# A change to a kernel

A Trainium2 kernel in Tile for eight cores. Each change is traced through the code before it is run; then its result is given, and at the end why.

## The inputs

From the reference program:

~~~python
D_MODEL = 2048
BATCH = 1
SEQ = 256
DEPTH = 1
CHUNK = 64
EPS = 1e-6
PLE_DIM = 256
POOL_WINDOWS = (2, 4, 8, 16)
POOL_WIDTH = D_MODEL // 2
POOL_GROUP_DIM = POOL_WIDTH // len(POOL_WINDOWS)
SGU_BLOCK = 128
SGU_GROUPS = 8
SGU_WIDTH = D_MODEL // 2
SGU_GROUP_DIM = SGU_WIDTH // SGU_GROUPS
N_IN = POOL_WIDTH + 2 * SGU_WIDTH
N_EXPERT_GROUPS = 4
EXPERTS_PER_GROUP = 8
N_EXPERTS = N_EXPERT_GROUPS * EXPERTS_PER_GROUP
TOP_K_EXPERT = 2
D_EXPERT = D_MODEL // 4
MOE_BLOCK_ROWS = 256
kernel_name = "hybrid_pool_sgu_hmoe_block"
~~~

The reference program's inputs, by name, type and shape, before any split over the cores:

~~~text
x: bfloat16 [1, 256, 2048]
p: bfloat16 [1, 1, 256, 256]
g_mix: bfloat16 [1, 2048]
w_in: bfloat16 [1, 2048, 3072]
w_pool: bfloat16 [1, 4, 256, 256]
pool_scale: bfloat16 [1, 1024]
w_branch_a: bfloat16 [1, 1024, 2048]
sgu_ln_g: bfloat16 [1, 1024]
sgu_ln_b: bfloat16 [1, 1024]
w_spatial: bfloat16 [1, 8, 128, 128]
b_spatial: bfloat16 [1, 8, 128]
w_branch_b: bfloat16 [1, 1024, 2048]
w_merge_gate: bfloat16 [1, 2048, 4096]
b_merge_gate: bfloat16 [1, 4096]
w_out: bfloat16 [1, 2048, 2048]
g_ffn: bfloat16 [1, 2048]
w_router_group: bfloat16 [1, 2048, 4]
b_router_group: bfloat16 [1, 4]
w_router_expert: bfloat16 [1, 4, 2048, 8]
b_router_expert: bfloat16 [1, 4, 8]
w_exp_gate: bfloat16 [1, 32, 2048, 512]
w_exp_up: bfloat16 [1, 32, 2048, 512]
w_exp_down: bfloat16 [1, 32, 512, 2048]
g_ple: bfloat16 [1, 2048]
w_ple_gate: bfloat16 [1, 2048, 2048]
b_ple_gate: bfloat16 [1, 2048]
w_ple_up: bfloat16 [1, 256, 2048]
g_final: bfloat16 [2048]
~~~

## The kernel

This version passes the check below. Parts that the changes do not touch are left out, as marked.

~~~python
import numpy as np
import concourse.bass as bass
from concourse import mybir
from concourse.masks import make_identity
BF = mybir.dt.bfloat16
FH = mybir.dt.float16
F32 = mybir.dt.float32
U32 = mybir.dt.uint32
ACT = mybir.ActivationFunctionType
OP = mybir.AluOpType
AX = mybir.AxisListType
ALL = ("core_a", "core_b", "hbm")
GROUPS = [list(range(8))]
D = 2048
EPS = 1e-6
SQD = float(D) ** 0.5
CAP = 64
COMPUTE = (mybir.EngineType.PE, mybir.EngineType.Activation, mybir.EngineType.DVE, mybir.EngineType.Pool)
CHUNKS = ((0, 512), (512, 512), (1024, 512), (1536, 256), (1792, 256))
def input_shard_spec():
    return {
        "w_branch_a": (None, None, ALL),
# ... lines 23 to 37 left out
    }
def _pool_tables():
    t = np.zeros((4, 256, 256), np.float32)
    for g, w in enumerate((2, 4, 8, 16)):
        for i in range(256):
            lo = max(0, i - w + 1)
            t[g, lo : i + 1, i] = 1.0 / min(i + 1, w)
            t[g, i, i] -= 1.0
    return t
def kernel(tc, ins, outs):
# ... lines 48 to 61 left out
    ):
        def ps(name, dt=F32):
            return psp.tile([128, 512 if dt == F32 else 1024], dt, name=name, tag="ps")
        mhalf = sb.tile([128, 2], F32, name="mhalf")
        nc.vector.memset(mhalf[:], -0.5)
        def rsqrt(dst, src, eps):
            w = dst.shape[1]
            nc.vector.tensor_scalar(dst, src, eps, None, OP.add)
            nc.gpsimd.tensor_tensor(dst, dst, mhalf[:, 0:w], OP.pow)
        pss = ps2.tile([128, 512], F32, name="pss")[:, 0:32]
        pz = [ps2.tile([128, 512], F32, name=f"pz{i}")[:, 0:256] for i in range(2)]
        def warm(n, after):
            for _ in range(n):
                tc.keep_in_program_order(
                    nc.tensor.matmul(pz[0], lhsT=after[:, 0:128], rhs=after, start=True, stop=True)
                )
        stA = sb.tile([128, 8, 4], F32, name="stA")
        agp = sb.tile([128, 8, 256], FH, name="agp", tag="c4", bufs=2)
        ags = sb.tile([128, 8, 256], FH, name="ags", tag="c4", bufs=2)
        awr = sb.tile([128, 8, 72], BF, name="awr")
        ax1 = sb.tile([128, 2, D], FH, name="ax1", tag="c8", bufs=2)
        agx = sb.tile([128, 8, 512], BF, name="agx", tag="c8", bufs=2)
        art = sb.tile([128, 2, 6], F32, name="art")
# ... lines 85 to 89 left out
        cc = front.__enter__()
        def gather(dst, src, sem, pat="R p f -> S p R f", **kw):
            inc = cc.remote_dma_broadcast_einops(dst, src, remote_sem=cc.sems[sem], repeat=pat, **kw)
            cc.wait_inc(cc.sems[sem], inc, acquire=[dst])
        def exchange(dst, src, sem, pat, **kw):
            inc = cc.remote_dma_broadcast_einops(dst, src, remote_sem=cc.sems[sem], rearrange=pat, **kw)
            cc.wait_inc(cc.sems[sem], inc, acquire=[dst])
        from concourse.mybir import DependencyClass, DependencyInfo, DependencyReason
        paced = []
        INFLIGHT = 4
        def load(dst, src, pace=True):
            d = nc.sync.dma_start(out=dst, in_=src)
            if pace:
                if len(paced) >= INFLIGHT:
                    tc.add_manual_dep(
                        d.ins,
                        paced[-INFLIGHT].ins.name,
                        DependencyInfo(DependencyClass.Sync, DependencyReason.DATA),
                        reason="bounded number of bulk loads in flight",
                    )
                paced.append(d)
            return d
        RING = 12
        def ring(name):
            return wp.tile([128, 16, 256], BF, name=name, tag="ring", bufs=RING)
        def pieces(dst, src, axis=1):
            n = dst.shape[axis] // 4
            for z in range(4):
                load(dst[:, z * n : z * n + n], src[:, z * n : z * n + n])
        rows = lambda ap: ap.rearrange("(r p) -> r p", p=128)
        vec = sb.tile([40, 128], BF, name="vec")
        nc.vector.memset(vec[:], 0.0)
        vg = sb.tile([32, 128], BF, name="vg")
        wsp = sb.tile([128, 128], BF, name="wsp")
# ... lines 124 to 131 left out
        xt = sb.tile([128, 2, D], BF, name="xt", tag="act8", bufs=2)
# ... lines 133 to 141 left out
        bt = sb.tile([128, 2, 256], FH, name="bt")
        xr = sb.tile([128, 512], BF, name="xr", tag="t1", bufs=4)
        wr = sb.tile([128, 2, 36], BF, name="wr")
        pt = sb.tile([128, 2, 256], BF, name="pt", tag="t1", bufs=4)
        wpu = sb.tile([128, 2, 256], BF, name="wpu", tag="t1", bufs=4)
        perm4 = sb.tile([128, 4], F32, name="perm4")
# ... lines 148 to 158 left out
            (vec[35:36, 4:36], ins["b_router_expert"][:, :, :].rearrange("a g e -> a (g e)")),
            (vg[0:16, :], rows(ins["g_ffn"][0])),
            (vg[16:32, :], rows(ins["g_ple"][0])),
            (wr[:, :, 0:4], ins["w_router_group"][0].rearrange("(m p) g -> p m g", p=128)),
        ]
        for m in range(2):
            small.append(
                (
                    wr[:, m, 4:36].rearrange("p (g e) -> p g e", g=4),
                    ins["w_router_expert"][0, :, m * 128 : (m + 1) * 128, :].rearrange("g p e -> p g e"),
                )
            )
        for j in range(4):
            small.append(
                (xr[j * 32 : (j + 1) * 32, :], ins["x"][0, bass.ds(pid_s * 32, 32), j * 512 : (j + 1) * 512])
            )
        small += [
            (perm4[:], sel_tab[:, :].rearrange("(c p) n -> p c n", p=128)[:, bass.ds(pid_s, 1)].squeeze(1)),
            (pt[:], ins["p"][0, 0].rearrange("(i p) n -> p i n", p=128)),
            (wpu[:], ins["w_ple_up"][0].rearrange("(k p) n -> p k n", p=128)),
        ]
        def some(n):
            for _ in range(min(n, len(small))):
                load(*small.pop(0), pace=False)
        some(3)
        wmg_d = ins["w_merge_gate"][0].rearrange("(j p) n -> p j n", p=128)
        wmg = [ring("wmg0"), ring("wmg1")]
        for q in range(2):
            for z in range(4):
                load(
                    wmg[q][:, z * 4 : z * 4 + 4, :],
                    wmg_d[:, z * 4 : z * 4 + 4, bass.ds(pid_s * 256 + 2048 * q, 256)],
                )
                some(1)
        wpl = sb.tile([128, 8, 256], BF, name="wpl")
        wab = ring("wab")
        wba, wbb = wab[:, 0:8, :], wab[:, 8:16, :]
        for dst, src in (
            (wpl[:], ins["w_pool"][0].rearrange("g (i p) n -> p (g i) n", p=128)),
            (wba, ins["w_branch_a"][0].rearrange("(k p) n -> p k n", p=128)),
            (wbb, ins["w_branch_b"][0].rearrange("(k p) n -> p k n", p=128)),
        ):
            for z in range(2):
                load(dst[:, z * 4 : z * 4 + 4], src[:, z * 4 : z * 4 + 4])
                some(1)
        wo = ring("wo")[:].rearrange("p a b -> p (a b)").rearrange("p (k n) -> p k n", n=D)
        for k in range(2):
            for z in range(2):
                load(
                    wo[:, k, z * 1024 : (z + 1) * 1024],
                    ins["w_out"][0, k * 128 : (k + 1) * 128, z * 1024 : (z + 1) * 1024],
                )
                some(1)
        some(9)
        wgd, wud, wdd = ins["w_exp_gate"][0], ins["w_exp_up"][0], ins["w_exp_down"][0]
        gu = [[[None] * 2 for _ in range(2)] for _ in range(4)]
        order = [
            (e, w, kh) for q in range(2) for kh in range(2) for w in range(2) for e in (2 * q, 2 * q + 1)
        ]
        def load_gu(e, w, kh):
            t = ring(f"gu{e}{w}{kh}")[:].rearrange("p a b -> p (a b)").rearrange("p (k n) -> p k n", n=512)
            pieces(t, (wgd, wud)[w][e, kh * 1024 : kh * 1024 + 1024].rearrange("(j p) n -> p j n", p=128))
            gu[e][w][kh] = t
        for o in order[:RING]:
            load_gu(*o)
        junkg = sb.tile([128, 2], F32, name="junkg")
        nc.scalar.activation(junkg[:], mhalf[:], ACT.Gelu_apprx_tanh)
        identf = sb.tile([128, 128], F32, name="identf")
        make_identity(nc, identf[:])
        ident = sb.tile([128, 128], BF, name="ident")
        nc.vector.tensor_copy(ident[:], identf[:])
        ones = sb.tile([128, 128], BF, name="ones")
        nc.vector.memset(ones[:], 1.0)
        onesf = sb.tile([128, 128], F32, name="onesf")
        nc.vector.memset(onesf[:], 1.0)
        ustr = sb.tile([128, 128], BF, name="ustr")
        nc.gpsimd.affine_select(
            out=ustr[:], in_=ones[:], compare_op=OP.is_gt, fill=0.0, base=0, pattern=[[1, 128]], channel_multiplier=-1
        )
        self32 = sb.tile([128, 2, 32], F32, name="self32")
        nc.vector.memset(self32[:], 0.0)
        sel = sb.tile([128, 2, 32], BF, name="sel")
        t32 = sb.tile([128, 32], F32, name="t32")
        for a in range(2):
            nc.vector.tensor_reduce(
                self32[:, a, a * 16 : a * 16 + 16], identf[:].rearrange("q (r p) -> q p r", p=16), AX.X, OP.add
            )
        nc.vector.tensor_copy(sel[:], self32[:])
        nc.vector.tensor_reduce(t32[:], identf[:].rearrange("q (j t) -> q t j", t=32), AX.X, OP.add)
        io64i = sb.tile([128, CAP], mybir.dt.int32, name="io64i")
        nc.gpsimd.iota(io64i[:], pattern=[[1, CAP]], base=0, channel_multiplier=0)
        io64 = sb.tile([128, CAP], F32, name="io64")
        nc.vector.tensor_copy(io64[:], io64i[:])
        iogi = sb.tile([128, 4, 8], mybir.dt.int32, name="iogi")
        nc.gpsimd.iota(iogi[:], pattern=[[1, 4], [0, 8]], base=0, channel_multiplier=0)
        iog = sb.tile([128, 32], F32, name="iog")
        nc.vector.tensor_copy(iog[:], iogi[:].rearrange("p a b -> p (a b)"))
        pgm = ps("pgm", BF)
        nc.tensor.transpose(pgm[:, 0:16], vec[0:16, :], ident[0:16, 0:16])
        gmixT = sb.tile([128, 16], F32, name="gmixT")
        nc.vector.tensor_scalar(gmixT[:], pgm[:, 0:16], SQD, None, OP.mult)
        hT = sb.tile([128, 16, 256], FH, name="hT", tag="act8", bufs=2)
        for jj in range(4):
            pT = ps("pT", BF)
            for j4 in range(4):
                j = jj * 4 + j4
                for i in range(2):
                    nc.tensor.transpose(
                        pT[:, j4 * 256 + i * 128 : j4 * 256 + i * 128 + 128], xt[:, i, j * 128 : (j + 1) * 128], ident[:]
                    )
            for j4 in range(4):
                j = jj * 4 + j4
                if j4 % 2:
                    nc.scalar.activation(
                        hT[:, j, :], pT[:, j4 * 256 : j4 * 256 + 256], ACT.Copy, scale=gmixT[:, j : j + 1]
                    )
                else:
                    nc.vector.tensor_scalar(
                        hT[:, j, :], pT[:, j4 * 256 : j4 * 256 + 256], gmixT[:, j : j + 1], None, OP.mult
                    )
        ssx4 = sb.tile([128, 2, 2], F32, name="ssx4")
        for hf in range(2):
            cols = slice(hf * 1024, hf * 1024 + 1024)
            junk = [sb.tile([128, 1024], BF, name="junk", tag="x2k", bufs=2) for _ in range(2)]
            nc.scalar.activation(junk[0][:], xt[:, 0, cols], ACT.Square, accum_out=ssx4[:, 0, hf : hf + 1])
            nc.vector.scalar_tensor_tensor(
                junk[1][:], xt[:, 1, cols], 1.0, xt[:, 1, cols], OP.mult, OP.mult, accum_out=ssx4[:, 1, hf : hf + 1]
            )
        ssx = sb.tile([128, 2], F32, name="ssx")
        nc.vector.tensor_reduce(ssx[:], ssx4[:], AX.X, OP.add)
        rsx = sb.tile([128, 2], F32, name="rsx")
        rsqrt(rsx[:], ssx[:], D * EPS)
        warm(18, hT[:, 8, :])
        gv = sb.tile([128, 2, 128], F32, name="gv", tag="j1", bufs=2)
        st = sb.tile([128, 2, 2], F32, name="st")
        asb = sb.tile([128, 2, 128], FH, name="asb")
        junk3 = sb.tile([128, 128], F32, name="junk3")
# ... lines 296 to 310 left out
        dg = sb.tile([128, 2, 128], F32, name="dg", tag="j1", bufs=2)
# ... lines 312 to 314 left out
        rxb = sb.tile([128, 256], F32, name="rxb")
        nc.vector.tensor_copy(rxb[:], prx[:, 0:256])
        pvec = ps("pvec", BF)
        nc.tensor.transpose(pvec[:, 0:40], vec[:], ident[0:40, 0:40])
        vt = sb.tile([128, 40], F32, name="vt")
        nc.vector.tensor_copy(vt[:], pvec[:, 0:40])
        lngT, lnbT = vt[:, 16:17], vt[:, 17:18]
        pscT = lambda k: vt[:, 18 + k : 19 + k]
        bmgh = sb.tile([128, 4], F32, name="bmgh")
        nc.vector.tensor_scalar(bmgh[:], vt[:, 36:40], 0.5, None, OP.mult)
        def row_bcast(dst, r):
            nc.tensor.matmul(
                dst, lhsT=ident[0:40, r : r + 1].to_broadcast([40, 128]), rhs=vec[:], start=True, stop=True
            )
        nc.vector.memset(wsp[0:64, 64:128], 0.0)
        pws = ps("pws", BF)
        nc.tensor.transpose(pws[:, 0:128], wsp[:], ident[:])
        wsT = sb.tile([128, 128], BF, name="wsT")
        nc.vector.tensor_copy(wsT[:], pws[:, 0:128])
        pbb = ps("pbb")
        nc.tensor.matmul(pbb[:, 0:128], lhsT=ones[:], rhs=wsT[:], start=True, stop=True)
        row_bcast(pbb[:, 128:256], 34)
        bsb = sb.tile([128, 128], F32, name="bsb")
        nc.vector.tensor_copy(bsb[:], pbb[:, 128:256])
        BB = sb.tile([128, 128], F32, name="BB")
# ... lines 340 to 343 left out
        poolT = sb.tile([128, 256], FH, name="poolT")
# ... lines 345 to 349 left out
        uT = sb.tile([128, 256], F32, name="uT")
        nc.vector.tensor_tensor(uT[:], pu[:, 0:256], rxb[:], OP.mult)
        nc.scalar.activation(uT[:], uT[:], ACT.Gelu_apprx_tanh)
        stS = sb.tile([128, 4], F32, name="stS")
        nc.vector.tensor_reduce(stS[:], stA[:].rearrange("p r f -> p f r"), AX.X, OP.add)
        mus = sb.tile([128, 2, 2], F32, name="mus")
        nc.vector.tensor_scalar(mus[:], stS[:].rearrange("p (i s) -> p i s", s=2), 1.0 / 1024, None, OP.mult)
        var = sb.tile([128, 2], F32, name="var")
        nc.vector.tensor_tensor(var[:], mus[:, :, 0], mus[:, :, 0], OP.mult)
        nc.vector.tensor_tensor(var[:], mus[:, :, 1], var[:], OP.subtract)
        nc.vector.tensor_scalar(var[:], var[:], 0.0, None, OP.max)
        rsv = sb.tile([128, 2], F32, name="rsv")
        rsqrt(rsv[:], var[:], EPS)
        vn = sb.tile([128, 2, 128], FH, name="vn")
# ... lines 364 to 367 left out
        sg1 = sb.tile([128, 256], F32, name="sg1", tag="j1", bufs=2)
        sguT = sb.tile([128, 256], FH, name="sguT")
# ... lines 370 to 375 left out
        gt = sb.tile([128, 4, 256], FH, name="gt")
        for q in range(4):
# ... lines 378 to 386 left out
            zg = sb.tile([128, 256], F32, name="zg", tag="j1", bufs=2)
            nc.vector.tensor_tensor(zg[:], pg[:, 0:256], rxb[:], OP.mult)
            nc.scalar.activation(gt[:, q, :], zg[:], ACT.Tanh, bias=bmgh[:, q : q + 1], scale=0.5)
        ypT = sb.tile([128, 8, 256], FH, name="ypT", tag="act8", bufs=2)
# ... lines 391 to 405 left out
        mt = sb.tile([128, 2, 2, 128], FH, name="mt", tag="t1", bufs=4)
        ta = sb.tile([128, 2, 256], F32, name="ta", tag="f2", bufs=3)
        tb = sb.tile([128, 2, 256], F32, name="tb", tag="f2", bufs=3)
        for (w, src, t, q0) in ((wba, ypT, ta, 0), (wbb, ags, tb, 2)):
            py = ps("py")
# ... lines 411 to 434 left out
        part = sb.tile([128, 2, D], FH, name="part", tag="act8", bufs=2)
# ... lines 436 to 456 left out
        rb = sb.tile([128, 640], F32, name="rb")
# ... lines 458 to 465 left out
        pgv = ps("pgv", BF)
        nc.tensor.transpose(pgv[:, 0:32], vg[:], ident[0:32, 0:32])
        gT = sb.tile([128, 32], F32, name="gT")
        nc.vector.tensor_scalar(gT[:], pgv[:, 0:32], SQD, None, OP.mult)
        gffnT, gpleT = gT[:, 0:16], gT[:, 16:32]
        spread = sb.tile([16, 4, 4, 32], BF, name="spread")
        nc.vector.tensor_copy(
            spread[:],
            ident[0:16, 0:16].rearrange("r (j c) -> r c j", c=4).unsqueeze(3).to_broadcast([16, 4, 4, 32]),
        )
        pgb = ps("pgb")
# ... lines 477 to 484 left out
        gffnb = sb.tile([128, 512], F32, name="gffnb")
        nc.vector.tensor_scalar(gffnb[:], pgb[:], SQD, None, OP.mult)
        wrg = sb.tile([128, 16, 36], F32, name="wrg")
# ... lines 488 to 494 left out
        for kk in range(2):
            for i in range(2):
                nc.tensor.transpose(
                    ppT[:, kk * 256 + i * 128 : kk * 256 + i * 128 + 128], pt[:, i, kk * 128 : (kk + 1) * 128], ident[:]
                )
        pTs = sb.tile([128, 2, 256], BF, name="pTs", tag="t1", bufs=4)
# ... lines 501 to 511 left out
        pup = sb.tile([128, 512], F32, name="pup")
# ... lines 513 to 523 left out
        x1 = sb.tile([128, 512], F32, name="x1")
        nc.vector.scalar_tensor_tensor(x1[:], px1[:], 0.5, xr[:], OP.mult, OP.add)
        xg = sb.tile([128, 512], BF, name="xg", tag="t1", bufs=4)
        nc.vector.tensor_tensor(xg[:], x1[:], gffnb[:], OP.mult)
        gather(agx[:], xg[:], 5, "R (q p) f -> S (R p) q f", sizes={"q": 8})
        ssp = sb.tile([128, 1], F32, name="ssp")
        junk4 = sb.tile([128, 512], F32, name="junk4", tag="f2", bufs=3)
# ... lines 531 to 533 left out
        x1T = sb.tile([128, 16, 32], F32, name="x1T")
# ... lines 535 to 542 left out
        rt = sb.tile([32, 6], F32, name="rt")
        nc.vector.memset(rt[:], 0.0)
        rs1 = rt[:, 0:1]
        nc.vector.tensor_scalar(rs1, plg[0:32, 64:65], D * EPS, None, OP.add)
        nc.gpsimd.tensor_tensor(rs1, rs1, mhalf[0:32, 0:1], OP.pow)
        lgt = sb.tile([32, 40], F32, name="lgt")
        nc.vector.memset(lgt[:], -1e30)
        gm = sb.tile([32, 8], F32, name="gm")
        gi = sb.tile([32, 8], U32, name="gi")
        gif = sb.tile([32, 1], F32, name="gif")
        ngm = sb.tile([32, 1], F32, name="ngm")
        gs = sb.tile([32, 1], F32, name="gs")
        pen = sb.tile([32, 32], F32, name="pen")
        em = sb.tile([32, 8], F32, name="em")
        ei = sb.tile([32, 8], U32, name="ei")
        junk5 = sb.tile([32, 4], F32, name="junk5")
        ed = sb.tile([32, 1], F32, name="ed")
        nc.vector.scalar_tensor_tensor(lgt[:, 0:4], plg[0:32, 0:4], rs1, rbias[0:32, 0:4], OP.mult, OP.add)
        nc.vector.scalar_tensor_tensor(lgt[:, 8:40], plg[0:32, 4:36], rs1, rbias[0:32, 4:36], OP.mult, OP.add)
        nc.vector.max(gm[:], lgt[:, 0:8])
        nc.vector.max_index(gi[:], gm[:], lgt[:, 0:8])
        nc.vector.tensor_scalar(ngm[:], gm[:, 0:1], -1.0, None, OP.mult)
        nc.scalar.activation(junk5[:], lgt[:, 0:4], ACT.Exp, bias=ngm[:], accum_out=gs[:])
        nc.vector.tensor_copy(gif[:], gi[:, 0:1])
        nc.vector.tensor_scalar(pen[:], iog[0:32, :], gif[:], -1e30, OP.not_equal, OP.mult)
        nc.vector.tensor_tensor(pen[:], pen[:], lgt[:, 8:40], OP.add)
        nc.vector.max(em[:], pen[:])
        nc.vector.max_index(ei[:], em[:], pen[:])
        nc.vector.tensor_copy(rt[:, 1:3], ei[:, 0:2])
        nc.vector.tensor_tensor(ed[:], em[:, 1:2], em[:, 0:1], OP.subtract)
        nc.scalar.activation(ed[:], ed[:], ACT.Exp)
        nc.vector.scalar_tensor_tensor(rt[:, 3:4], ed[:], 1.0, gs[:], OP.add, OP.mult)
        nc.vector.reciprocal(rt[:, 3:4], rt[:, 3:4])
        nc.vector.tensor_tensor(rt[:, 4:5], rt[:, 3:4], ed[:], OP.mult)
        gather(art[:], rt[:], 6, "R (a p) f -> S (R p) a f", sizes={"a": 2})
        front.__exit__(None, None, None)
        rsh, eif, wts = art[:, :, 0], art[:, :, 1:3], art[:, :, 3:5]
        m12 = sb.tile([128, 2, 2, 4], F32, name="m12")
        for i in range(2):
            for s in range(2):
                nc.vector.tensor_scalar(m12[:, i, s, :], perm4[:], eif[:, i, s : s + 1], None, OP.is_equal)
        msel = sb.tile([128, 2, 4], BF, name="msel")
        nc.vector.tensor_tensor(msel[:], m12[:, :, 0, :], m12[:, :, 1, :], OP.add)
        ppos = ps("ppos")
        nc.tensor.matmul(ppos[:, 0:4], lhsT=ustr[:], rhs=msel[:, 0, :], start=True, stop=True)
        nc.tensor.matmul(ppos[:, 4:8], lhsT=ones[:], rhs=msel[:, 0, :], start=True, stop=False)
        nc.tensor.matmul(ppos[:, 4:8], lhsT=ustr[:], rhs=msel[:, 1, :], start=False, stop=True)
        pos = sb.tile([128, 2, 4], F32, name="pos")
        nc.vector.tensor_copy(pos[:].rearrange("p a b -> p (a b)"), ppos[:, 0:8])
        mrs = sb.tile([128, 2, 4], F32, name="mrs")
        wsel = sb.tile([128, 2, 4], F32, name="wsel")
        for i in range(2):
            nc.vector.tensor_scalar(mrs[:, i, :], msel[:, i, :], art[:, i, 0:1], None, OP.mult)
            nc.vector.tensor_scalar(wsel[:, i, :], m12[:, i, 0, :], wts[:, i, 0:1], None, OP.mult)
            nc.vector.scalar_tensor_tensor(
                wsel[:, i, :], m12[:, i, 1, :], wts[:, i, 1:2], wsel[:, i, :], OP.mult, OP.add
            )
        P = sb.tile([128, 2, 4 * CAP], BF, name="P")
        W = sb.tile([128, 2, 4 * CAP], BF, name="W")
        for (t, v) in ((P, mrs), (W, wsel)):
            for i in range(2):
                for e in range(4):
                    nc.vector.tensor_scalar(
                        t[:, i, e * CAP : (e + 1) * CAP], io64[:], pos[:, i, e : e + 1], v[:, i, e : e + 1], OP.is_equal, OP.mult
                    )
        XT = sb.tile([128, 16, 256], BF, name="XT", tag="act8", bufs=2)
        for r in range(8):
            pX = ps("pX")
            for m in range(2):
                j, c = divmod(2 * r + m, 4)
                for i in range(2):
                    nc.tensor.matmul(
                        pX[:, m * 256 : (m + 1) * 256],
                        lhsT=agx[:, 2 * j + i, c * 128 : (c + 1) * 128],
                        rhs=P[:, i, :],
                        start=(i == 0),
                        stop=(i == 1),
                    )
            dst = XT[:, 2 * r : 2 * r + 2, :].rearrange("p a b -> p (a b)")
            if r % 2:
                nc.scalar.copy(dst, pX[:])
            else:
                nc.vector.tensor_copy(dst, pX[:])
        oh = sb.tile([128, 2, 2, 32], BF, name="oh", tag="x2g", bufs=2)
        for i in range(2):
            for s in range(2):
                nc.vector.tensor_scalar(oh[:, i, s, :], io64i[:, 0:32], eif[:, i, s : s + 1], None, OP.is_equal)
        pcn = ps("pcn")
        for i in range(2):
            for s in range(2):
                nc.tensor.matmul(
                    pcn[:, 0:32], lhsT=ones[:], rhs=oh[:, i, s, :], start=(i + s == 0), stop=(i + s == 2)
                )
        cmax = sb.tile([1, 1], F32, name="cmax")
        cmaxi = sb.tile([1, 1], mybir.dt.int32, name="cmaxi")
        nc.vector.tensor_reduce(cmax[:], pcn[0:1, 0:32], AX.X, OP.max)
        nc.vector.tensor_copy(cmaxi[:], cmax[:])
        fullest = nc.values_load(cmaxi[0:1, 0:1], engines=COMPUTE, min_val=0, max_val=256)
        with tc.If(fullest > CAP, preferred_fallthrough_block=False):
            wov = sb.tile([128, 2, 4], F32, name="wov")
            nc.vector.scalar_tensor_tensor(
                wov[:].rearrange("p a b -> p (a b)"),
                pos[:].rearrange("p a b -> p (a b)"),
                float(CAP),
                wsel[:].rearrange("p a b -> p (a b)"),
                OP.is_ge,
                OP.mult,
            )
            dgr = sb.tile([128, 2, 128], BF, name="dgr", tag="t1", bufs=4)
            for i in range(2):
                nc.vector.tensor_scalar(dgr[:, i, :], identf[:], art[:, i, 0:1], None, OP.mult)
            h2T = sb.tile([128, 16, 256], BF, name="h2T", tag="act8", bufs=2)
            for k in range(16):
                j, c = divmod(k, 4)
                ph = ps("ph")
                for i in range(2):
                    nc.tensor.matmul(
                        ph[:, i * 128 : (i + 1) * 128],
                        lhsT=agx[:, 2 * j + i, c * 128 : (c + 1) * 128],
                        rhs=dgr[:, i, :],
                        start=True,
                        stop=True,
                    )
                nc.vector.tensor_copy(h2T[:, k, :], ph[:, 0:256])
            ohT = sb.tile([128, 4, 4, 256], BF, name="ohT", tag="c8", bufs=2)
            for e in range(4):
                acc = [ps(f"og{i}") for i in range(4)]
                for kb in range(4):
                    for w, src in ((0, wgd), (1, wud)):
                        wt_ = sb.tile([128, 4, 512], BF, name="owt", tag="c4", bufs=2)
                        nc.gpsimd.dma_start(
                            out=wt_[:], in_=src[e, kb * 512 : kb * 512 + 512].rearrange("(j p) n -> p j n", p=128)
                        )
                        for k4 in range(4):
                            for i in range(2):
                                nc.tensor.matmul(
                                    acc[2 * w + i][:],
                                    lhsT=h2T[:, kb * 4 + k4, i * 128 : (i + 1) * 128],
                                    rhs=wt_[:, k4, :],
                                    start=(kb == 0 and k4 == 0),
                                    stop=(kb == 3 and k4 == 3),
                                )
                for i in range(2):
                    osil = sb.tile([128, 512], F32, name="osil", tag="f2", bufs=3)
                    ohid = sb.tile([128, 512], BF, name="ohid", tag="t1", bufs=4)
                    nc.scalar.activation(osil[:], acc[i][:], ACT.Silu)
                    nc.vector.tensor_tensor(osil[:], osil[:], acc[2 + i][:], OP.mult)
                    nc.vector.tensor_scalar(ohid[:], osil[:], wov[:, i, e : e + 1], None, OP.mult)
                    pot = ps("pot", BF)
                    for j in range(4):
                        nc.tensor.transpose(
                            pot[:, j * 128 : (j + 1) * 128], ohid[:, j * 128 : (j + 1) * 128], ident[:]
                        )
                    nc.vector.tensor_copy(
                        ohT[:, e, :, i * 128 : (i + 1) * 128], pot[:, 0:512].rearrange("p (j t) -> p j t", j=4)
                    )
            ov = h2T[:].rearrange("p k t -> p (k t)").rearrange("p (r k t) -> p r k t", r=8, k=16)
            for n in range(4):
                acc = [ps(f"od{i}") for i in range(4)]
                for e in range(4):
                    wt_ = sb.tile([128, 4, 512], BF, name="owd", tag="c4", bufs=2)
                    nc.gpsimd.dma_start(
                        out=wt_[:], in_=wdd[e].rearrange("(j p) n -> p j n", p=128)[:, :, n * 512 : (n + 1) * 512]
                    )
                    for b in range(4):
                        for j in range(4):
                            nc.tensor.matmul(
                                acc[b][:, 0:256],
                                lhsT=wt_[:, j, b * 128 : (b + 1) * 128],
                                rhs=ohT[:, e, j, :],
                                start=(e == 0 and j == 0),
                                stop=(e == 3 and j == 3),
                            )
                for b in range(4):
                    for a in range(2):
                        nc.vector.tensor_copy(
                            ov[:, :, n * 4 + b, a * 16 : a * 16 + 16],
                            acc[b][:, a * 128 : (a + 1) * 128].rearrange("p (r t) -> p r t", r=8),
                        )
            with tc.collective(replica_groups=GROUPS, shared_outs=[agx[:]], sems=1) as cc:
                exchange(agx[:], ov.rearrange("p r k t -> p r (k t)"), 0, "R p S f -> S p R f")
            for r in range(8):
                nc.vector.tensor_tensor(
                    x1T[:].rearrange("p k t -> p (k t)"), x1T[:].rearrange("p k t -> p (k t)"), agx[:, r, :], OP.add
                )
        for o in order[RING:]:
            load_gu(*o)
        wdn, pair = [], []
        for lo, wd in CHUNKS:
            if lo % 512 == 0:
                pair = [
                    ring(f"d{lo}{q}")[:].rearrange("p a b -> p (a b)").rearrange("p (c h k n) -> p c h k n", h=2, k=4, n=wd)
                    for q in range(2)
                ]
            ts = [t[:, (lo % 512) // wd] for t in pair]
            for q in range(2):
                for hh in range(2):
                    for z in range(0, 4, 2048 // 2 // wd):
                        zs = slice(z, z + 2048 // 2 // wd)
                        load(
                            ts[q][:, hh, zs],
                            wdd[2 * q + hh].rearrange("(j p) n -> p j n", p=128)[:, zs, lo : lo + wd],
                        )
            wdn.append(ts)
        wpg = ring("wpg")
        pieces(wpg, ins["w_ple_gate"][0].rearrange("(k p) n -> p k n", p=128))
        a2a = [sb.tile([128, 2048], BF, name=f"a2a{z}", tag="c4", bufs=2) for z in range(2)]
        ag2 = sb.tile([128, 4096], BF, name="ag2", tag="c8", bufs=2)
        ssA = sb.tile([128, 8, 32], F32, name="ssA")
        ax2 = sb.tile([128, 8, 64], F32, name="ax2")
        ag3 = sb.tile([128, 2, 8, 129], U32, name="ag3", tag="c8", bufs=2)
        tail = tc.collective(
            replica_groups=GROUPS,
            shared_outs=[a2a[0][:], a2a[1][:], ag2[:], ssA[:], ax2[:], ag3[:]],
            sems=2 * len(CHUNKS) + 5,
        )
        cc = tail.__enter__()
        pS = ps("pS", BF)
        for q in range(2):
            for i in range(2):
                nc.tensor.transpose(
                    pS[:, q * 256 + i * 128 : q * 256 + i * 128 + 128], W[:, i, q * 128 : (q + 1) * 128], ident[:]
                )
        S = sb.tile([128, 2, 256], BF, name="S")
        for a in range(2):
            nc.vector.tensor_copy(
                S[:].rearrange("p q (r a t) -> p q r a t", r=8, a=2)[:, :, :, a, :],
                pS[:, 0:512].rearrange("p (q a r t) -> p q a r t", q=2, a=2, r=8)[:, :, a],
            )
        hid = sb.tile([128, 2, 512], BF, name="hid")
        hidT = sb.tile([128, 2, 4, 128], BF, name="hidT")
        sil = sb.tile([128, 512], F32, name="sil", tag="f2", bufs=3)
        for q in range(2):
            pgt, put = ps("pgt"), ps("put")
            for kh, w, pt_ in ((0, 0, pgt), (0, 1, put), (1, 0, pgt), (1, 1, put)):
                for k in range(kh * 8, kh * 8 + 8):
                    for hh in range(2):
                        e = 2 * q + hh
                        nc.tensor.matmul(
                            pt_[64 * hh : 64 * hh + 64, :],
                            lhsT=XT[:, k, e * CAP : (e + 1) * CAP],
                            rhs=gu[e][w][k // 8][:, k % 8, :],
                            start=(k == 0),
                            stop=(k == 15),
                        )
            nc.scalar.activation(sil[:], pgt[:], ACT.Silu)
            nc.vector.tensor_tensor(hid[:, q, :], sil[:], put[:], OP.mult)
            phT = ps("phT", BF)
            for j in range(4):
                nc.tensor.transpose(phT[:, j * 128 : (j + 1) * 128], hid[:, q, j * 128 : (j + 1) * 128], ident[:])
            nc.vector.tensor_copy(hidT[:, q].rearrange("p a b -> p (a b)"), phT[:, 0:512])
        x2T = sb.tile([128, 16, 32], F32, name="x2T")
        last = len(CHUNKS) - 1
        def landing(t, n):
            lo, wd = CHUNKS[n]
            lo = lo * 2 % t.shape[1]
            return t[:, lo : lo + 2 * wd].rearrange("p (r f) -> p r f", r=8)
        def combine(n):
            lo, wd = CHUNKS[n]
            nk = wd // 128
            ks = slice(lo // 128, lo // 128 + nk)
            src = landing(a2a[lo // 1024], n)
            pacc = ps("pacc")
            for r in range(8):
                nc.tensor.matmul(
                    pacc[:, 0 : nk * 32], lhsT=ident[:], rhs=src[:, r, :], start=(r == 0), stop=(r == 7)
                )
            nc.vector.tensor_tensor(
                x2T[:, ks, :], pacc[:, 0 : nk * 32].rearrange("p (k t) -> p k t", k=nk), x1T[:, ks, :], OP.add
            )
            x2g = sb.tile([128, 4, 32], BF, name="x2g", tag="x2g", bufs=2)
            nc.vector.tensor_tensor(
                x2g[:, 0:nk, :], x2T[:, ks, :], gpleT[:, ks].unsqueeze(2).to_broadcast([128, nk, 32]), OP.mult
            )
            gather(landing(ag2, n), x2g[:, 0:nk, :].rearrange("p k t -> p (k t)"), len(CHUNKS) + n)
            sq2 = sb.tile([128, 4, 32], BF, name="sq2", tag="sq2", bufs=2)
            nc.scalar.activation(sq2[:, 0:nk, :], x2T[:, ks, :], ACT.Square)
            for k in range(nk):
                nc.tensor.matmul(
                    pss, lhsT=ones[:], rhs=sq2[:, k, :], start=(n == 0 and k == 0), stop=(n == last and k == nk - 1)
                )
        def regroup(n):
            lo, wd = CHUNKS[n]
            nk = wd // 128
            t = a2a[lo // 1024]
            lo = lo * 2 % t.shape[1]
            x2k[n] = t[:, lo : lo + 2 * wd].rearrange("p (k t) -> p k t", k=nk)
            tc.keep_in_program_order(
                nc.vector.tensor_copy(
                    x2k[n].rearrange("p k (r t) -> p r k t", r=8),
                    landing(ag2, n).rearrange("p r (k t) -> p r k t", k=nk),
                )
            )
        def gate(n):
            lo, wd = CHUNKS[n]
            nk = wd // 128
            for i in range(2):
                for k in range(nk):
                    mm = nc.tensor.matmul(
                        pz[i],
                        lhsT=x2k[n][:, k, i * 128 : (i + 1) * 128],
                        rhs=wpg[:, lo // 128 + k, :],
                        start=(n == 0 and k == 0),
                        stop=(n == last and k == nk - 1),
                    )
                    tc.keep_in_program_order(mm)
        x2k = {}
        for n, (lo, wd) in enumerate(CHUNKS):
            nk, hw = wd // 128, wd // 2
            y = sb.tile([128, 2, 512], BF, name="y", tag="y", bufs=2)
            mo = sb.tile([128, 8, 128], BF, name="mo", tag="mo", bufs=2)
            mov = mo[:].rearrange("p r f -> p (r f)")[:, 0 : 2 * wd].rearrange("p (r k t) -> p r k t", r=8, t=32)
            for q in range(2):
                pyd = ps("pyd")
                for j in range(4):
                    for hh in range(2):
                        nc.tensor.matmul(
                            pyd[64 * hh : 64 * hh + 64, 0:wd],
                            lhsT=hidT[:, q, j, 64 * hh : 64 * hh + 64],
                            rhs=wdn[n][q][:, hh, j, :],
                            start=(j == 0),
                            stop=(j == 3),
# ... lines 865 to 890 left out
        ss2 = sb.tile([128, 32], F32, name="ss2")
# ... lines 892 to 909 left out
        rs2 = sb.tile([128, 2], F32, name="rs2")
# ... lines 911 to 913 left out
        x2c = sb.tile([128, 2, 256], F32, name="x2c", tag="f2", bufs=3)
# ... lines 915 to 925 left out
        x2 = sb.tile([128, 512], F32, name="x2", tag="f2", bufs=3)
        nc.scalar.copy(x2[:], px2[:])
        zt = sb.tile([128, 512], F32, name="zt", tag="f2", bufs=3)
        x3 = sb.tile([128, 512], F32, name="x3", tag="f2", bufs=3)
        x3g = sb.tile([128, 2, 129], U32, name="x3g")
        junk6 = sb.tile([128, 256], F32, name="junk6", tag="j1", bufs=2)
# ... lines 932 to 943 left out
        rs3 = sb.tile([128, 2], F32, name="rs3")
        ot = sb.tile([128, 2, D], BF, name="ot", tag="act8", bufs=2)
        for i in range(2):
            nc.vector.tensor_reduce(
                rs3[:, i : i + 1], ag3[:, i][:, :, 128:129].bitcast(F32).rearrange("p r f -> p f r"), AX.X, OP.add
            )
            rsqrt(rs3[:, i : i + 1], rs3[:, i : i + 1], D * EPS)
# ... lines 951 to 965 left out
~~~

## The check

Each version is built for the chip and then run in the instruction-level simulator with its race detector on. The run must end, and the outputs must be finite and agree with the reference within bounds. A version can fail by a data race, a semaphore race, a deadlock, NaN or inf, wrong values, a read of memory that it has not written, or a refusal by the build. The simulator fills memory that was never written with NaN and refuses most reads of bytes that still belong to an earlier tile. Tile gives a tile its slot at its first write; tiles of one tag take their slots in the order in which the code first writes them, while other ready work may be reordered; a deadlock over slots is found when the kernel is built.

## Change 1, to the kernel above

~~~diff
--- before.py
+++ after.py
@@ -219,7 +219,7 @@
             t = ring(f"gu{e}{w}{kh}")[:].rearrange("p a b -> p (a b)").rearrange("p (k n) -> p k n", n=512)
             pieces(t, (wgd, wud)[w][e, kh * 1024 : kh * 1024 + 1024].rearrange("(j p) n -> p j n", p=128))
             gu[e][w][kh] = t
-        for o in order[:RING]:
+        for o in order:
             load_gu(*o)
         junkg = sb.tile([128, 2], F32, name="junkg")
         nc.scalar.activation(junkg[:], mhalf[:], ACT.Gelu_apprx_tanh)
@@ -605,6 +605,20 @@
                     nc.vector.tensor_scalar(
                         t[:, i, e * CAP : (e + 1) * CAP], io64[:], pos[:, i, e : e + 1], v[:, i, e : e + 1], OP.is_equal, OP.mult
                     )
+        oh = sb.tile([128, 2, 2, 32], BF, name="oh", tag="x2g", bufs=2)
+        for i in range(2):
+            for s in range(2):
+                nc.gpsimd.tensor_scalar(oh[:, i, s, :], io64i[:, 0:32], eif[:, i, s : s + 1], None, OP.is_equal)
+        pcn = ps("pcn")
+        for i in range(2):
+            for s in range(2):
+                nc.tensor.matmul(
+                    pcn[:, 0:32], lhsT=ones[:], rhs=oh[:, i, s, :], start=(i + s == 0), stop=(i + s == 2)
+                )
+        cmax = sb.tile([1, 1], F32, name="cmax")
+        cmaxi = sb.tile([1, 1], mybir.dt.int32, name="cmaxi")
+        nc.vector.tensor_reduce(cmax[:], pcn[0:1, 0:32], AX.X, OP.max)
+        nc.vector.tensor_copy(cmaxi[:], cmax[:])
         XT = sb.tile([128, 16, 256], BF, name="XT", tag="act8", bufs=2)
         for r in range(8):
             pX = ps("pX")
@@ -623,21 +637,42 @@
                 nc.scalar.copy(dst, pX[:])
             else:
                 nc.vector.tensor_copy(dst, pX[:])
-        oh = sb.tile([128, 2, 2, 32], BF, name="oh", tag="x2g", bufs=2)
-        for i in range(2):
-            for s in range(2):
-                nc.vector.tensor_scalar(oh[:, i, s, :], io64i[:, 0:32], eif[:, i, s : s + 1], None, OP.is_equal)
-        pcn = ps("pcn")
-        for i in range(2):
-            for s in range(2):
-                nc.tensor.matmul(
-                    pcn[:, 0:32], lhsT=ones[:], rhs=oh[:, i, s, :], start=(i + s == 0), stop=(i + s == 2)
-                )
-        cmax = sb.tile([1, 1], F32, name="cmax")
-        cmaxi = sb.tile([1, 1], mybir.dt.int32, name="cmaxi")
-        nc.vector.tensor_reduce(cmax[:], pcn[0:1, 0:32], AX.X, OP.max)
-        nc.vector.tensor_copy(cmaxi[:], cmax[:])
-        fullest = nc.values_load(cmaxi[0:1, 0:1], engines=COMPUTE, min_val=0, max_val=256)
+        pS = ps("pS", BF)
+        for q in range(2):
+            for i in range(2):
+                nc.tensor.transpose(
+                    pS[:, q * 256 + i * 128 : q * 256 + i * 128 + 128], W[:, i, q * 128 : (q + 1) * 128], ident[:]
+                )
+        S = sb.tile([128, 2, 256], BF, name="S")
+        for a in range(2):
+            nc.vector.tensor_copy(
+                S[:].rearrange("p q (r a t) -> p q r a t", r=8, a=2)[:, :, :, a, :],
+                pS[:, 0:512].rearrange("p (q a r t) -> p q a r t", q=2, a=2, r=8)[:, :, a],
+            )
+        hid = sb.tile([128, 2, 512], BF, name="hid")
+        hidT = sb.tile([128, 2, 4, 128], BF, name="hidT")
+        def hidden(q):
+            sil = sb.tile([128, 512], F32, name="sil", tag="f2", bufs=3)
+            pgt, put = ps("pgt"), ps("put")
+            for kh, w, pt_ in ((0, 0, pgt), (0, 1, put), (1, 0, pgt), (1, 1, put)):
+                for k in range(kh * 8, kh * 8 + 8):
+                    for hh in range(2):
+                        e = 2 * q + hh
+                        nc.tensor.matmul(
+                            pt_[64 * hh : 64 * hh + 64, :],
+                            lhsT=XT[:, k, e * CAP : (e + 1) * CAP],
+                            rhs=gu[e][w][k // 8][:, k % 8, :],
+                            start=(k == 0),
+                            stop=(k == 15),
+                        )
+            nc.scalar.activation(sil[:], pgt[:], ACT.Silu)
+            nc.vector.tensor_tensor(hid[:, q, :], sil[:], put[:], OP.mult)
+            phT = ps("phT", BF)
+            for j in range(4):
+                nc.tensor.transpose(phT[:, j * 128 : (j + 1) * 128], hid[:, q, j * 128 : (j + 1) * 128], ident[:])
+            nc.vector.tensor_copy(hidT[:, q].rearrange("p a b -> p (a b)"), phT[:, 0:512])
+        hidden(0)
+        fullest = nc.values_load(cmaxi[0:1, 0:1], engines=COMPUTE, skip_runtime_bounds_check_because="a count of tokens")
         with tc.If(fullest > CAP, preferred_fallthrough_block=False):
             wov = sb.tile([128, 2, 4], F32, name="wov")
             nc.vector.scalar_tensor_tensor(
@@ -725,8 +760,6 @@
                 nc.vector.tensor_tensor(
                     x1T[:].rearrange("p k t -> p (k t)"), x1T[:].rearrange("p k t -> p (k t)"), agx[:, r, :], OP.add
                 )
-        for o in order[RING:]:
-            load_gu(*o)
         wdn, pair = [], []
         for lo, wd in CHUNKS:
             if lo % 512 == 0:
@@ -757,40 +790,7 @@
             sems=2 * len(CHUNKS) + 5,
         )
         cc = tail.__enter__()
-        pS = ps("pS", BF)
-        for q in range(2):
-            for i in range(2):
-                nc.tensor.transpose(
-                    pS[:, q * 256 + i * 128 : q * 256 + i * 128 + 128], W[:, i, q * 128 : (q + 1) * 128], ident[:]
-                )
-        S = sb.tile([128, 2, 256], BF, name="S")
-        for a in range(2):
-            nc.vector.tensor_copy(
-                S[:].rearrange("p q (r a t) -> p q r a t", r=8, a=2)[:, :, :, a, :],
-                pS[:, 0:512].rearrange("p (q a r t) -> p q a r t", q=2, a=2, r=8)[:, :, a],
-            )
-        hid = sb.tile([128, 2, 512], BF, name="hid")
-        hidT = sb.tile([128, 2, 4, 128], BF, name="hidT")
-        sil = sb.tile([128, 512], F32, name="sil", tag="f2", bufs=3)
-        for q in range(2):
-            pgt, put = ps("pgt"), ps("put")
-            for kh, w, pt_ in ((0, 0, pgt), (0, 1, put), (1, 0, pgt), (1, 1, put)):
-                for k in range(kh * 8, kh * 8 + 8):
-                    for hh in range(2):
-                        e = 2 * q + hh
-                        nc.tensor.matmul(
-                            pt_[64 * hh : 64 * hh + 64, :],
-                            lhsT=XT[:, k, e * CAP : (e + 1) * CAP],
-                            rhs=gu[e][w][k // 8][:, k % 8, :],
-                            start=(k == 0),
-                            stop=(k == 15),
-                        )
-            nc.scalar.activation(sil[:], pgt[:], ACT.Silu)
-            nc.vector.tensor_tensor(hid[:, q, :], sil[:], put[:], OP.mult)
-            phT = ps("phT", BF)
-            for j in range(4):
-                nc.tensor.transpose(phT[:, j * 128 : (j + 1) * 128], hid[:, q, j * 128 : (j + 1) * 128], ident[:])
-            nc.vector.tensor_copy(hidT[:, q].rearrange("p a b -> p (a b)"), phT[:, 0:512])
+        hidden(1)
         x2T = sb.tile([128, 16, 32], F32, name="x2T")
         last = len(CHUNKS) - 1
         def landing(t, n):
~~~

### Trace

1. The hunks in order.
 - (a) `for o in order:` puts all 16 expert tiles of tag "ring" before the `If`, where 12 stood before.
 - (b) `oh` (tag "x2g"), `pcn` (tag "ps"), `cmax` and `cmaxi` move ahead of `XT`. The four one-hot writes go from VectorE to `nc.gpsimd.tensor_scalar`.
 - (c) `pS`, `S`, `hid`, `hidT` move ahead of the `If`. The SwiGLU body becomes `hidden(q)`, with `sil` (tag "f2") made on each call, and `hidden(0)` runs ahead of the `If`.
 - (d) `values_load` comes after `hidden(0)`, without `min_val`/`max_val` and with a skip argument.
 - (e) The four late `load_gu` calls go.
 - (f) `hidden(1)` stands where the old loop was.

2. Ring slots, RING = 12. The tiles in write order are wva, wu_in, wmg0, wmg1, wab, wo (0 to 5), then the 16 expert tiles (6 to 21). `order` runs q, kh, w, e, so positions 0 to 7 are experts 0 and 1, with kh=0 at 0 to 3 and kh=1 at 4 to 7. Positions 8 to 15 are experts 2 and 3. Positions 0 to 5 fill slots 6 to 11, and positions 6 and 7 reuse the slots of wva and wu_in. Positions 8 to 11 reuse the slots of wmg0, wmg1, wab, wo, as before the change. Positions 12 to 15 need slots 6 to 9, whose tiles are experts 0 and 1, kh=0.

3. Can positions 12 to 15 ever get those slots before the `If`? Their last readers are the matmuls of `hidden(0)` with `rhs=gu[e][w][k // 8][:, k % 8, :]` for k = 0 to 7. Had `hidden(0)` stayed behind the `If`, loads traced ahead of it would need a release from beyond it. Here `hidden(0)` is written before `with tc.If`, so loads and release lie on the same side.

4. Does `hidden(0)` need anything queued behind the blocked loads? It reads gu[0] and gu[1], both w, both kh: positions 0 to 7, all written earlier. Position 7 reuses the slot of wu_in, whose readers lie in the front part. It also needs `XT`, which needs `agx`, `P` and the front gathers, none of which reads positions 8 to 15. The chain is gu[0..7] and XT, then the kh=0 matmuls, then loads 12 to 15. It has no edge back.

5. Pacing: `paced[-INFLIGHT]` is the load four earlier. The first piece of position 12 waits for the first piece of position 11, which waits for wo's slot; wo's readers lie in the front part. Each such edge points backwards in load order. Nothing needed by step 4 is a paced load after position 11.

6. Does the `front` collective add a barrier? Positions 12 to 15 are traced between `front.__enter__()` and `front.__exit__`, but their release comes after the exit. The old text has a related crossing: the `wdn` and `wpg` loads precede `tail.__enter__()` while the hidden-loop matmuls that free their slots follow it. That shows an entry does not bar such a release; it does not show the exit. The printed lines put no barrier there, so this remains a small uncertainty.

7. After the `If`: the down tiles are two each for lo = 0, 512, 1024, 1536, eight in all, then `wpg`. As tiles 22 to 30 they need the slots of positions 4 to 12. Positions 4 to 7 are free after `hidden(0)`. Positions 8 to 12 are freed by `hidden(1)`, which reads gu[2] and gu[3], loaded in (a). `hidden(1)` reads no down tile, so no cycle arises there. The first `wdn` use is in the CHUNKS loop, after it.

8. Does every `gu` entry exist at its use? `gu[e][w][kh] = t` runs for all 16 before either call. The pieces axis is 8 k-rows of 512, in four pieces of 2, covering each whole tile. No unwritten byte is read.

9. PSUM. `pss`, `pz0`, `pz1` take three banks; the "ps" count is left out. The `If` has four `acc` live at once, so it needs at least four. `hidden` holds `pgt`, `put` and then `phT`: three. `pcn` is released by its `tensor_reduce`, the `pX` tiles by their copies, and `pS` by the two S copies. Nothing of tag "ps" stays live into the `If`, so its `acc` and `pot` tiles still fit.

10. Accumulation. `pcn` starts at (0,0) and stops at (1,1), with both middle matmuls plain, in its own bank. In `hidden`, hh=0 writes partitions 0 to 63 and hh=1 writes 64 to 127. The Trainium skill's page on PSUM says the first matmul clears bits only over the bank times the quadrants written, so the second half's start leaves the first half's sum alone. k = 0, 8 and 15 give start, plain, and stop.

11. SBUF tags. "f2" has three slots: `ta`, `tb`, `junk4` precede the first `sil`, and all are front temporaries. `osil` inside the `If` comes next, then the second `sil`. The first `sil` is released by the product into `hid[:, 0]`. "x2g" still holds `oh`, then the `x2g` tiles. In "act8", `XT` was already live across the `If` for the old loop, and `h2T` takes the other slot. `S`, `hid`, `hidT` have their own default tags; their sizes are unchanged and no `If` line writes them.

12. Values over the branch. `hidden(0)` writes only `hid[:, 0]` and `hidT[:, 0]`. The overflow path changes `agx` and `x1T`, and reads `wsel`, `pos`, `art`. `XT` is computed from `agx` before the `If`, so the later exchange into `agx` cannot alter it. W is complete before the `pS` transposes.

13. The Pool operands. `io64i`, `eif` (a view of `art`) and `oh` are all SBUF, so the ban on PSUM for GpSimd is not touched. `io64i` comes from `iota` on the same engine and each core reads its own 16 partitions, so the cross-core hazard of the Trainium skill's GPSIMD page does not arise. `art` arrives by gather 6 with `acquire=[dst]`, and its dependency is tracked for any reader. Indices up to 31 compare exactly. Whether Pool accepts `is_equal` with an int32 source and fp32 pointer scalar the Trainium skill does not say.

14. `values_load`. Its source `cmaxi` is written by `tensor_copy` earlier. The count is at most 256 by construction, and `fullest > CAP` needs only a comparison. The dropped range feeds no address. The builder's treatment of the keyword cannot be settled from the text, and no printed line contradicts it.

15. Weighing. No certain fault was found. The riskiest new access is the load of positions 12 to 15 into slots still read by experts 0 and 1. It is closed by `hidden(0)` standing before `with tc.If`, with its inputs all from positions 0 to 7. What remains is a builder refusal over the Pool operation or the `values_load` form, or a slot cycle at the front's exit. The forecast is a pass.

Verdict before the run: it passes the check (chance of passing: 80 in 100).

### Result

The version passed the check.

## Why change 1 passed

A near version deadlocked:

~~~text
concourse.bass_interp.DeadlockException: Deadlock detected!
Tile osil_1166 (needed by I-1010, BassTileConditionalBlock from kernel.py::676) is waiting for a slot of tag 'f2' of pool 'sb' (bufs=3); only 1 of that tag's slots is held (by sil_929), but this control-flow block can't start until as many are free as its body uses.
Tile d10240_1874 (needed by I-1876, InstDMACopy from kernel.py::101) is waiting for a slot of tag 'ring' of pool 'wp' (bufs=12); all of that tag's slots are held by d00_1854, d01_1855, d5120_1864, d5121_1865, gu200_229, gu201_249, gu210_239, gu211_259, gu300_234, gu301_254, gu310_244, gu311_264.
[cut]
~~~

From that version to this one:

~~~diff
--- before.py
+++ after.py
@@ -652,6 +652,6 @@
         hid = sb.tile([128, 2, 512], BF, name="hid")
         hidT = sb.tile([128, 2, 4, 128], BF, name="hidT")
-        sil = sb.tile([128, 512], F32, name="sil", tag="f2", bufs=3)
         def hidden(q):
+            sil = sb.tile([128, 512], F32, name="sil", tag="f2", bufs=3)
             pgt, put = ps("pgt"), ps("put")
             for kh, w, pt_ in ((0, 0, pgt), (0, 1, put), (1, 0, pgt), (1, 1, put)):
~~~

The easiest place to break is tag "f2" at `with tc.If`. The deciding rule comes from the near version's message: a control-flow block "can't start until as many are free as its body uses".

The body makes eight `osil` tiles on three slots. With one slot held, two were free and did not suffice, so the body needs all three.

In the near version one `sil` stood outside `hidden`. It was written by `hidden(0)` before the `If` and again by `hidden(1)` after it, so its slot could not be released in between. `sil_929` waited for `hidden(1)`, and `hidden(1)` waited for the block.

The ring line follows from the same knot. The eight held `gu2..` and `gu3..` tiles are read by `hidden(1)`, and with four `d` tiles they fill 12 slots, so `d10240` waits.

Here `sil = sb.tile(... tag="f2", bufs=3)` is the first line inside `hidden`. The first tile's last reader is `nc.vector.tensor_tensor(hid[:, q, :], sil[:], put[:], OP.mult)`, ahead of the `If`. The second tile is first written behind it.

In the kernel before the change, the single `sil` was safe because both of its uses stood after the `If`.

The trace in hindsight. Step 11 decided it: the first `sil` "is released by the product into `hid[:, 0]`", before the block. It did not state that the block needs all three "f2" slots free at its start. Step 15 named the ring loads as riskiest, while the near version's knot began at `sil`.

Step 12 is false: "`hidden(0)` writes only `hid[:, 0]` and `hidT[:, 0]`". It also writes `sil`, `pgt`, `put` and `phT`, and `sil` is the tile that mattered.

Step 9 leaned on the left-out "ps" count and step 6 on an unseen exit. The pass settles both for the build, and also step 13's Pool operands and step 14's keyword for the builder and simulator. A chip run was not run.

To carry over. When work on a tile is split so that part runs before a `tc.If` and part after, check whether one tile is used on both sides and whether its tag is also used in the body: such a tile can hold a slot that the block needs free before it starts.
